# A change to a kernel

A Trainium2 kernel in raw Bass. Each change is traced through the code before it is run; then its result is given, and at the end why.

## The inputs

From the reference program:

~~~python
D_MODEL = 1024
BATCH = 1
SEQ = 512
DEPTH = 2
HEAD_DIM = 64
N_EVEN = (DEPTH + 1) // 2
N_ODD = DEPTH // 2
A_HEADS = D_MODEL // (4 * HEAD_DIM)
B_HEADS = D_MODEL // (2 * HEAD_DIM)
IDX_HEADS = 8
IDX_DIM = 64
TOPK_MAX = 256
C_HEADS = D_MODEL // HEAD_DIM
C_KV_HEADS = C_HEADS // 4
WINDOW = 128
FFN_HIDDEN = ((8 * D_MODEL // 3 + 255) // 256) * 256
Q_BLOCK = 128
NORM_EPS = 1e-6
EVEN_SIZES = (A_HEADS * 2 * HEAD_DIM,
              A_HEADS * 2 * HEAD_DIM,
              A_HEADS * 2 * HEAD_DIM,
              B_HEADS * HEAD_DIM,
              HEAD_DIM,
              HEAD_DIM,
              IDX_HEADS * IDX_DIM,
              IDX_DIM,
              IDX_HEADS)
EVEN_COLS = sum(EVEN_SIZES)
ODD_SIZES = (C_HEADS * HEAD_DIM, C_KV_HEADS * HEAD_DIM, C_KV_HEADS * HEAD_DIM)
ODD_COLS = sum(ODD_SIZES)
N_MIXERS = 2
N_A_LAYERS = (DEPTH + N_MIXERS - 1) // N_MIXERS
N_B_LAYERS = DEPTH // N_MIXERS
SSM_EXPAND = 2
D_INNER = SSM_EXPAND * D_MODEL
def setup_inputs(seed=0):
    out = dict(first_inputs(seed))
    for name, value in second_inputs(seed + 1).items():
        if name != "x":
            out[name + "_2"] = value
    return out
def setup_inputs(seed=0):
    import zlib
    import numpy as np
    out = dict(_drawn_inputs(seed))
    spreads = {}
    factors = {'norm_mix': 2.715,
     'norm_ffn': 4.725,
     'qn_a': 8.0,
     'kn_a': 8.0,
     'lam_q1': 5.867,
     'lam_k1': 8.0,
     'lam_q2': 5.776,
     'lam_k2': 8.0,
     'subln_a': 8.0,
     'qn_b': 8.0,
     'kn_b': 8.0,
     'qn_c': 8.0,
     'kn_c': 8.0,
     'sinks_c': 45.48,
     'cv_norm_2': 68.178,
     'cv_b_pw1_2': 162.968,
     'cv_dw_b_2': 200.0,
     'cv_ln_b_2': 114.229,
     'cv_b_pw2_2': 83.731,
     'ssm_norm_2': 5.618,
     'ssm_conv_b_2': 8.0,
     'ssm_d_2': 57.224,
     'ssm_gate_norm_2': 8.0,
     'cv_ln_g_2': 48.234,
     'ffn_norm_2': 6.909}
    for name, (base, spread) in spreads.items():
        noise = np.random.default_rng([zlib.crc32(name.encode()), seed]).standard_normal(out[name].shape)
        drawn = base * np.exp(spread * noise) if base else spread * noise
        out[name] = __import__('jax').numpy.asarray(drawn.astype(out[name].dtype))
    for name, factor in factors.items():
        out[name] = (out[name] * factor).astype(out[name].dtype)
    return out
~~~

## The kernel

This version passes the check below. Parts that the changes do not touch are left out, as marked.

~~~python
import math
from contextlib import ExitStack
import concourse.bass as bass
from concourse import mybir
ALU = mybir.AluOpType
ACT = mybir.ActivationFunctionType
AX_X = mybir.AxisListType.X
F32 = mybir.dt.float32
F32R = mybir.dt.float32r
P = 128
S = 512
NT = S // P
D = 1024
DC = D // P
HD = 64
F = 2816
FC = F // P
SLOT_W = 256
SLOT_K = 8
A_HEADS, B_HEADS, I_HEADS, C_HEADS, KV_HEADS = 4, 8, 8, 16, 4
TOPK = 128
DI = 2048
# ... lines 23 to 33 left out
AQ, AK, AV, BQ, BK, BV, IQ, IK, IW = 0, 512, 1024, 1536, 2048, 2112, 2176, 2688, 2752
# ... lines 35 to 41 left out
    at, out = 0, {}
# ... lines 43 to 49 left out
def stack_rows():
    at = 0
    for name, n in [("ada_b", 96), ("norm_mix", 16), ("c", 8), ("qk_gain", 6)]:
# ... lines 53 to 55 left out
    at = 128
# ... lines 57 to 63 left out
    at = 256
# ... lines 65 to 68 left out
    ROWS["dw_w"] = 384
stack_rows()
# ... lines 71 to 89 stand in the diff
    order = [("n0", 0, 1), ("even", 13, 13), ("n1", 0, 1), ("n2", 0, 1), ("n3", 0, 1),
             ("n4", 0, 1), ("n5", 0, 1), ("n6", 0, 1), ("ln", 8, 1), ("n7", 0, 1)]
    if sublayers < 8:
        order = order[:order.index((f"n{sublayers}", 0, 1))]
    z = r = 0
    squares, roots = {}, {}
    for name, n, m in order + [("n8", 0, 1)]:
# ... lines 97 to 100 left out
def build(nc, t, out, sublayers=8):
    with ExitStack() as ctx:
# ... lines 103 to 105 left out
        def place(name, shape, dt=F32, offset=None):
            nbytes = 4
            for n in shape[1:]:
                nbytes *= n
            if offset is None:
                offset = base[0]
                base[0] += (nbytes + 31) // 32 * 32
            return nc.alloc_sbuf_tensor_at(name, shape, dt, offset=offset)
# ... lines 114 to 123 left out
        ident = place("ident", [P, P])
# ... lines 125 to 128 left out
        after = place("after", [P, P])
# ... lines 130 to 134 left out
        mod = place("mod", [P, 96])
        cond = place("cond", [P, DC])
# ... lines 137 to 159 left out
        def in_big(name, shape, kb, dt=F32):
            nbytes = 4
            for n in shape[1:]:
                nbytes *= n
            assert kb * KB + nbytes <= big_size, name
            return place(name, shape, dt, offset=big + int(kb * KB))
        x_tok = in_big("x_tok", [P, NT, D], 0)
        rows = in_big("rows", [P, NSTACK, P], 16)
        lam_row = in_big("lam_row", [1, 4, HD], 20)
        lam_prod = in_big("lam_prod", [1, 2, HD], 21)
# ... lines 170 to 177 stand in the diff
        iq = in_big("iq", [P, 4, S], 24)
        bk = in_big("bk", [P, S], 32)
# ... lines 180 to 185 left out
        neg = [in_big(f"neg{j}", [P, 2, S], (68, 84)[j]) for j in range(2)]
        prob = [in_big(f"prob{j}", [P, 2, S], 72 + 4 * j) for j in range(3)]
# ... lines 188 to 194 stand in the diff
        eps_col = {1e-6: place("eps6", [P, 1]), 1e-5: place("eps5", [P, 1])}
        subln_col = place("subln_col", [P, 1])
# ... lines 197 to 232 left out
        bank = [ctx.enter_context(nc.psum_tensor(f"bank{j}", [P, S], F32)) for j in range(8)]
# ... lines 234 to 241 left out
        ada_full = {kb: sem(f"ada_full{kb}") for kb in ADA_EARLY}
        ada_used = sem("ada_used")
        ada_copied = sem("ada_copied")
        ada_col = sem("ada_col")
        ada_added = sem("ada_added")
# ... lines 247 to 289 left out
        idx_summed = sem("idx_summed")
# ... lines 291 to 410 left out
        def dense(d):
            g, r = divmod(d // 2, 5)
# ... lines 413 to 422 left out
        SQ_BASE, ROOT_BASE = square_counts(n_sub)
        block = ctx.enter_context(nc.Block())
        ORDER = ["even", "out0", "gu0", "down0", "odd", "out1", "gu1", "down1", "ssm", "ssm_out", "gu2", "down2",
# ... lines 426 to 433 left out
        def col_range(name, j, n):
# ... lines 435 to 444 stand in the diff
        LATE = {5: 0, 7: 1}
# ... lines 446 to 449 left out
        def ssm_loads(sp, load_slot):
# ... lines 451 to 453 left out
            for g in range(MG):
                at = n + 1 + 5 * g
                for j in range(2):
                    c0 = DI + S * g + SLOT_W * j
                    load_slot(at + j, [(0, w[:, c0:c0 + SLOT_W])])
                c0 = 2 * DI + P * g
                load_slot(at + 2, [(0, w[:, c0:c0 + P]), (P, w[:, c0 + S:c0 + S + P])])
                for j in range(2):
                    c0 = S * g + SLOT_W * j
                    load_slot(at + 3 + j, [(0, w[:, c0:c0 + SLOT_W])])
# ... lines 464 to 466 left out
        def _(sp):
            def row128(ap):
                return ap.rearrange("(r p) -> r p", p=P)
            def load_rows(stack, row, src, signal=params_later):
                n = src.shape[0]
                sp.dma_start(rows[row:row + n, stack, 0:src.shape[1]], src).then_inc(signal, 16)
            load_rows(0, ROWS["c"], row128(t["c"][0]), params_in)
            sp.dma_start(x_tok[:], t["x"][0].rearrange("(t p) d -> p t d", p=P)).then_inc(params_in, 16)
            load_rows(0, ROWS["ada_b"], t["ada_b"].rearrange("l (r p) -> (l r) p", p=P), params_in)
            load_rows(0, ROWS["norm_mix"], t["norm_mix"].rearrange("l (r p) -> (l r) p", p=P), params_in)
            for j, name in enumerate(["qn_a", "kn_a", "qn_b", "kn_b", "qn_c", "kn_c"]):
                r = ROWS["qk_gain"] + j
                sp.dma_start(rows[r:r + 1, 0, :].rearrange("o (a d) -> o a d", a=2),
                             t[name].unsqueeze(1).to_broadcast([1, 2, HD])).then_inc(params_in, 16)
            def later_loads():
                load_rows(1, ROWS["norm_ffn"] - 128, t["norm_ffn"].rearrange("l (r p) -> (l r) p", p=P))
                load_rows(1, ROWS["ffn_norm"] - 128, t["ffn_norm_2"].rearrange("l (r p) -> (l r) p", p=P))
                for name, src in [("cv_norm", "cv_norm_2"), ("cv_b_pw1", "cv_b_pw1_2"), ("cv_dw_b", "cv_dw_b_2"),
                                  ("cv_ln_g", "cv_ln_g_2"), ("cv_ln_b", "cv_ln_b_2"), ("cv_b_pw2", "cv_b_pw2_2"),
                                  ("ssm_norm", "ssm_norm_2"), ("ssm_conv_b", "ssm_conv_b_2")]:
                    load_rows(1, ROWS[name] - 128, row128(t[src][0]))
# ... lines 488 to 495 left out
            def bcast_loads():
                sp.wait_ge(ada_used, 1)
                for j, name in enumerate(["lam_q1", "lam_k1", "lam_q2", "lam_k2"]):
                    sp.dma_start(lam_row[0:1, j, :], t[name]).then_inc(bcast_in, 16)
                for dst, name in [(sink_row, "sinks_c"), (dtb_row, "ssm_dt_bias_2"), (alog_row, "ssm_a_log_2"),
                                  (dskip_row, "ssm_d_2")]:
                    sp.dma_start(dst[:], t[name].partition_broadcast(P)
                                 if len(t[name].shape) == 1 else t[name][0].partition_broadcast(P)).then_inc(bcast_in, 16)
            def load_slot(n, parts):
                if n >= 2:
                    sp.wait_ge(w_split, 2 * (n - 1))
# ... lines 507 to 522 stand in the diff
                def gate_up(i):
                    for j, w in enumerate((wg, wu)):
                        sp.wait_ge(w_split, i * 4 + 2 * (n0 + j - 1))
                        sp.dma_start(w_raw[(n0 + j) % 2][:], w.rearrange("(k p) m -> p k m", p=P)[
                            :, :, bass.ds(i * SLOT_W, SLOT_W)]).then_inc(w_full[(n0 + j) % 2], 16)
                with sp.Fori(0, FC // 2) as i:
                    gate_up(i)
                n0 = SLOT[f"down{f}"]
                with sp.Fori(0, 2) as i:
                    for j in range(6):
                        g, k0 = divmod(j, 3)
                        nk = 8 if k0 < 2 else FC - 16
                        sp.wait_ge(w_split, i * 12 + 2 * (n0 + j - 1))
                        sp.dma_start(w_raw[(n0 + j) % 2][:, 0:nk, :],
                                     wd.rearrange("(k p) m -> p k m", p=P)[
                                         :, 8 * k0:8 * k0 + nk, bass.ds(i * 2 * SLOT_W + g * SLOT_W, SLOT_W)]
                                     ).then_inc(w_full[(n0 + j) % 2], 16)
            we = t["w_in_even"][0]
            even = [[(0, we[:, BK:BK + HD]), (64, we[:, BK:BK + HD]), (128, we[:, IK:IK + HD]), (192, we[:, IK:IK + HD])],
# ... lines 542 to 562 stand in the diff
                load_swiglu(0)
            if n_sub > 2:
# ... lines 565 to 575 left out
            if n_sub > 4:
                ssm_loads(sp, load_slot)
            if n_sub > 5:
                load_swiglu(2)
            if n_sub > 6:
                for j in range(4):
                    for q, c0 in enumerate((256 * j, D + 256 * j)):
                        load_slot(SLOT["cv"] + 2 * j + q, [(0, t["cv_w_pw1_2"][0][:, c0:c0 + 256])])
# ... lines 584 to 587 left out
            sp.wait_ge(out_copied, DC)
            for i in range(NT):
                sp.dma_start(out[0, P * i:P * i + P, :], y_out[:, i, :]).then_inc(out_dma, 16)
            sp.wait_ge(out_dma, 16 * NT)
# ... lines 592 to 602 left out
        def scan_pool(pool):
# ... lines 604 to 606 left out
            def low_half(d):
                n, m = n0 + 3 + d // 2, d % 2
                half = slice(P * m, P * m + P)
# ... lines 610 to 657 left out
        def _(pool):
            step = [0]
            def then(ins):
                step[0] += 1
                ins.then_inc(consts, 1)
                pool.wait_ge(consts, step[0])
            then(pool.memset(ident[:], 0.0))
            then(pool.affine_select(out=ident[:], in_=ident[:], compare_op=ALU.not_equal, fill=1.0, base=0,
                                    pattern=[[-1, P]], channel_multiplier=1))
            then(pool.memset(ones[:], 1.0))
# ... lines 668 to 676 stand in the diff
            then(pool.iota(dist_win[:], pattern=[[-1, 2 * P]], base=P, channel_multiplier=1, allow_small_or_imprecise_dtypes=True))
            then(pool.affine_select(out=upto[:], in_=upto[:], compare_op=ALU.is_ge, fill=0.0, base=0,
                                    pattern=[[1, P]], channel_multiplier=-1))
            then(pool.affine_select(out=after[:], in_=after[:], compare_op=ALU.is_gt, fill=0.0, base=0,
                                    pattern=[[-1, P]], channel_multiplier=1))
            then(pool.affine_select(out=dist[:], in_=dist[:], compare_op=ALU.is_ge, fill=BIG, base=S - P,
                                    pattern=[[-1, S]], channel_multiplier=1))
            then(pool.affine_select(out=dist_win[:], in_=dist_win[:], compare_op=ALU.is_ge, fill=BIG, base=P,
                                    pattern=[[-1, 2 * P]], channel_multiplier=1))
            then(pool.affine_select(out=dist_win[:], in_=dist_win[:], compare_op=ALU.is_gt, fill=BIG, base=0,
                                    pattern=[[1, 2 * P]], channel_multiplier=-1))
            assert step[0] == N_CONSTS, step[0]
            def odd_units():
                n0, U = SLOT["odd"], O_UNITS
                def low_half(j):
                    n, m = o_slot(j)
                    n += 2
                    half = slice(P * m, P * m + P)
                    pool.wait_ge(w_rounded, 2 * n + m + 1)
                    pool.tensor_tensor(w_lo[n % 2][:, :, half], w_raw[n % 2][:, :, half], w_hi[n % 2][:, :, half].bitcast(F32),
                                       ALU.subtract).then_inc(w_split, 1)
                def even_out(u):
# ... lines 699 to 702 left out
                    pool.tensor_tensor(p, p, pinv[:, e:e + 2].unsqueeze(2).to_broadcast([P, 2, w]), ALU.mult).then_inc(o_evened, 1)
# ... lines 704 to 708 left out
            def low_part(n, parity, nk, width):
                for m in range(2):
                    half = slice(width // 2 * m, width // 2 * m + width // 2)
                    pool.wait_ge(w_rounded, n * 2 + (m + 1))
                    pool.tensor_tensor(w_lo[parity][:, 0:nk, half], w_raw[parity][:, 0:nk, half],
                                       w_hi[parity][:, 0:nk, half].bitcast(F32), ALU.subtract).then_inc(w_split, 1)
# ... lines 715 to 783 left out
        def ssm_pe(pe, take, freed, one_cm, slot_cm, h_chunk, follows):
# ... lines 785 to 792 left out
            def turn(d):
# ... lines 794 to 796 left out
                src = tmp[d % 2] if kind == "x" else b_cm[g % 2]
# ... lines 798 to 1052 left out
        def _(pe):
            freed = [None] * 8
            def take(b, by, count):
                if freed[b] is not None:
                    pe.wait_ge(*freed[b])
                freed[b] = (by, count)
                return bank[b]
# ... lines 1060 to 1114 left out
            def norm_sums(nn):
# ... lines 1116 to 1123 left out
                for i in range(NT):
                    tok = slice(P * i, P * i + P)
# ... lines 1126 to 1128 left out
            def spread(nn):
                pe.wait_ge(rinv_ready, ROOT_BASE[f"n{nn}"] + 1)
                take(4, h_scaled, H_BASE[nn] + DC)
                for i in range(NT):
                    ins = pe.matmul(bank[4][:, P * i:P * i + P], norm_col[:, i:i + 1].to_broadcast([P, P]), ident[:],
                                    start=True, stop=True)
                ins.then_inc(rinv_spread, 1)
            def h_chunk(nh):
                def wait(k):
                    if nh in LATE:
                        pe.wait_ge(xg_ready, DC * LATE[nh] + k + 1)
# ... lines 1140 to 1167 stand in the diff
            pe.transpose(bank[5][:, 0:n], rows[0:n, 0, :], ident[0:n, 0:n]).then_inc(rows_t, 1)
            freed[5] = (cols_ready, 1)
            for c in range(DC):
                take(c % 4, x_ready, c + 1)
                for i in range(NT):
                    ins = pe.transpose(bank[c % 4][:, P * i:P * i + P], x_tok[:, i, P * c:P * c + P], ident[:])
                ins.then_inc(x_t, 1)
# ... lines 1175 to 1184 stand in the diff
                pe.wait_ge(params_later, 16 * N_LATER_LOADS)
                take(5, cols_ready, NSTACK)
                for s in range(1, NSTACK):
                    n = STACK_ROWS[s]
                    ins = pe.transpose(bank[5][:, P * (s - 1):P * (s - 1) + n], rows[0:n, s, :], ident[0:n, 0:n])
# ... lines 1190 to 1193 left out
            def project(parts, nh, base_slot, qk_sq0, qk_root0, qk0, plain0, after_slot=None, mid_slot=None):
# ... lines 1195 to 1273 left out
            def swiglu(f, nh, then_norm):
# ... lines 1275 to 1284 left out
                def gate_up(i):
                    for j, (by, c0) in enumerate((gate_freed, (gated, m0 + AHEAD))):
                        pe.wait_ge(by, i * 2 + c0)
# ... lines 1288 to 1314 left out
            def attention():
# ... lines 1316 to 1328 left out
                def turn(n):
                    diff, i, q, w = att_unit(n)
                    pe.wait_ge(p_scaled, n + 1)
                    src = prob[n % 3]
# ... lines 1333 to 1363 left out
                def tile_back(k):
                    pe.wait_ge(yb_scaled, k + 1)
                    take(5, yb_ready, k + 1)
                    for c in range(4):
# ... lines 1368 to 1375 stand in the diff
                        turn(s - LAG)
# ... lines 1377 to 1379 left out
                    elif n < N_UNITS and n % 4 == 3 and n >= 0:
# ... lines 1381 to 1389 stand in the diff
                w = P * (i + 1)
                take(b, idx_relu, v + 1)
                lo = HD * (h % 2)
# ... lines 1393 to 1399 stand in the diff
                    pe.wait_ge(plain_copied, 7)
                    for v in range(4 * (s - 4), 4 * (s - 4) + 4):
# ... lines 1402 to 1409 stand in the diff
            out_project(SLOT["out0"], 8, lambda k: h_hi[:, k, :], lambda k: h_lo[:, k, :],
# ... lines 1411 to 1433 left out
        def ssm_act(act, round_half):
# ... lines 1435 to 1438 left out
            act.activation(root[0][:], bank[7][:], ACT.Copy).then_inc(dt_cm_in, 1)
# ... lines 1440 to 1453 left out
            def copy_out(d):
# ... lines 1455 to 1459 left out
                act.activation(out_, bank[3][:].rearrange("p (i q) -> p i q", q=P), ACT.Copy).then_inc(conv_copied, 1)
# ... lines 1461 to 1521 left out
        def odd_act(act, round_half):
            n0, U = SLOT["odd"], O_UNITS
            def square(j):
# ... lines 1525 to 1529 left out
                if j >= KV_HEADS:
                    act.activation(cq[:, j - 4, :], bank[O_BANK[j]][:], ACT.Copy, scale=qk_gain[:, 4:5]).then_inc(o_copied, 1)
# ... lines 1532 to 1555 left out
            def copy_turned(u):
# ... lines 1557 to 1560 left out
                act.activation(o_pt[i][:, 0:w // P, :, hp % 2, :].rearrange("p b t q -> p t b q"),
                               bank[5][:, 0:2 * w].rearrange("p (t b q) -> p t b q", t=2, q=P), ACT.Copy).then_inc(o_ptcopied, 1)
            def round_y(u):
# ... lines 1564 to 1567 left out
                act.activation(oy_hi[:, 2 * g:2 * g + 2, P * i:P * i + P], bank[2][:, 0:2 * P].rearrange("p (h q) -> p h q", q=P),
                               ACT.Copy).then_inc(o_yhi, 1)
# ... lines 1570 to 1602 left out
        def _(act):
            chain = [0]
            def link(ins):
                chain[0] += 1
                ins.then_inc(act_chain, 1)
                act.wait_ge(act_chain, chain[0])
# ... lines 1609 to 1613 left out
            def round_half(n, m):
# ... lines 1615 to 1617 left out
                half = slice(half_w * m, half_w * m + half_w)
# ... lines 1619 to 1624 left out
                act.activation(w_hi[n % 2][:, 0:nk, half], w_raw[n % 2][:, 0:nk, half], ACT.Copy).then_inc(w_rounded, 1)
# ... lines 1626 to 1631 left out
            def gained(nn, c0, c1):
# ... lines 1633 to 1635 left out
                for c in range(c0, c1):
                    act.activation(h_hi[:, c, :], x_cm[:, c, :], ACT.Copy, scale=col(name, at + c)).then_inc(xg_rounded, 1)
# ... lines 1638 to 1665 left out
            def project(parts, base_slot, sq0, root0, qk0, dests, after_slot=None, mid_slot=None):
# ... lines 1667 to 1679 left out
                for s, part in enumerate(parts):
# ... lines 1681 to 1694 left out
                    for m in range(2):
                        b = (2 * s + m) % 4
                        act.wait_ge(w_used, 2 * n + m + 1)
                        if part[m] in ("q", "qk"):
# ... lines 1699 to 1702 left out
                            if part[m] == "q":
                                to, g = (bq[:, qk - 1, :], 2) if qk <= 4 else (aq[:, qk - 5, :], 0)
                                act.activation(to, bank[b][:], ACT.Copy, scale=qk_gain[:, g:g + 1]).then_inc(q_copied, 1)
# ... lines 1706 to 1719 left out
            def attention():
                def turned_copy(n):
                    diff, i, q, w = att_unit(n)
                    act.wait_ge(p_turned, n + 1)
                    if diff:
                        if n >= 2:
                            act.wait_ge(pv_done, n - 1)
                        act.activation(prob_t[n % 2][:, 0:w], bank[4][:, 0:w], ACT.Copy).then_inc(pt_copied, 1)
# ... lines 1728 to 1755 left out
                def dsa_high(d):
                    i = DSA_TILES[d]
                    act.wait_ge(pv_done, N_DIFF + d + 1)
                    act.activation(h_hi[:, 4:8, P * i:P * i + P], bank[6][:].rearrange("p (c q) -> p c q", q=P), ACT.Copy
                                   ).then_inc(y_rounded, 1)
# ... lines 1761 to 1770 stand in the diff
                        square_y((s - 8) // 4)
                    if s == 22:
# ... lines 1773 to 1779 left out
            def swiglu(f, nn, then_norm):
                m0, n0 = FC * f, SLOT[f"gu{f}"]
                def round_in_loop(i, j, m):
                    par = (n0 + j) % 2
                    half = slice(P * m, P * m + P)
# ... lines 1785 to 1787 left out
                    act.activation(w_hi[par][:, :, half], w_raw[par][:, :, half], ACT.Copy).then_inc(w_rounded, 1)
                with act.Fori(0, FC // 2) as i:
# ... lines 1790 to 1798 left out
                    for q in range(2):
                        round_in_loop(i, 1, q)
                        act.wait_ge(gated, i * 2 + (m0 + q + 1 + AHEAD))
                        act.activation(a_hi[:, bass.ds(i * 2 + q, 1), :], tmp[q][:].unsqueeze(1), ACT.Copy
                                       ).then_inc(a_rounded, 1)
                round_and_square(SLOT[f"down{f}"], 3, then_norm)
            def round_slots(base, n):
                for j in range(n):
# ... lines 1807 to 1818 stand in the diff
                act.wait_ge(x_t, c + 1)
                act.activation(x_cm[:, c, :], bank[c % 4][:], ACT.Copy).then_inc(x_ready, 1)
            norm_squares(0)
            rms("n0", (x_sq_summed, 1), D, NORM_EPS[0])
            round_slots(-2, 2)
            norm(0)
            def even_dest(s, m):
                if s == 0:
                    act.activation(ik[:], bank[1][:], ACT.Copy).then_inc(plain_copied, 1)
                elif s == 1:
                    if m == 0:
                        act.activation(score[:, 0, :], bank[2][:], ACT.Copy).then_inc(bv_cm_in, 1)
                elif s in (2, 3):
                    if s == 2 and m == 0:
                        act.wait_ge(bv_turned, 1)
                        v = bank[3][:].rearrange("p (i w) -> p i w", i=NT)
                        act.activation(bv[:], v[:, :, 0:HD], ACT.Copy).then_inc(plain_copied, 1)
                        act.activation(iw[:], v[:, :, P - I_HEADS:P], ACT.Copy, scale=I_HEADS ** -0.5
                                       ).then_inc(plain_copied, 1)
                    c = 2 * (s - 2) + m
                    act.activation(iq[:, c, :], bank[(2 * s + m) % 4][:], ACT.Copy).then_inc(plain_copied, 1)
                else:
                    v = bank[(2 * s + m) % 4][:].rearrange("p (i w) -> p i w", i=2)
# ... lines 1842 to 1848 stand in the diff
                if not 4 <= s < 10:
                    return
                for v in range(4 * (s - 4), 4 * (s - 4) + 4):
                    i, h = idx_units[v]
                    act.wait_ge(idx_summed, v + 1)
                    if v >= 2:
                        act.wait_ge(idx_added, v - 1)
                    w = P * (i + 1)
# ... lines 1857 to 1864 stand in the diff
            round_and_square(SLOT["out0"], 1, follows(1))
            if n_sub > 1:
# ... lines 1867 to 1882 left out
            if n_sub > 6:
# ... lines 1884 to 1911 left out
                for c in range(DC):
# ... lines 1913 to 1916 left out
                    act.activation(ln_hi[:, c, :], stage[c % 4][:], ACT.Copy).then_inc(h_rounded, 1)
# ... lines 1918 to 1922 left out
        def ssm_dve(dve, link):
# ... lines 1924 to 1926 left out
            dve.tensor_tensor(dt_tok[:], bank[6][:].rearrange("p (i w) -> p i w", i=NT)[:, :, P - MH:P], bc_tile(dtb_row[:]),
                              ALU.add).then_inc(dt_step, 1)
# ... lines 1929 to 1965 left out
            def weights(u):
                for q in range(2):
# ... lines 1968 to 1970 left out
                    dve.tensor_tensor(e, e, cb_mask[u % 2][:].unsqueeze(1).to_broadcast([P, 4, P]), ALU.mult).then_inc(mix_ready, 1)
# ... lines 1972 to 1985 left out
            def carry_state(u):
# ... lines 1987 to 1996 left out
                else:
                    dve.tensor_tensor(state[:], state[:], bank[4][:], ALU.add).then_inc(st_done, 1)
# ... lines 1999 to 2039 left out
        def cv_dve(dve, link):
# ... lines 2041 to 2043 left out
            def own_taps(c):
# ... lines 2045 to 2056 left out
                dve.tensor_tensor(v, bank[6 + c % 2][:], v, ALU.add).then_inc(taps_done, 1)
            def glu_pair(j):
                for c in (2 * j, 2 * j + 1):
                    dve.wait_ge(sig_done, c + 1)
                    dve.scalar_tensor_tensor(out=u_pad[:, c, pad:pad + S], in0=bank[c % 2][:], scalar=col("cv_b_pw1", c),
                                             in1=tmp[c % 2][:], op0=ALU.add, op1=ALU.mult).then_inc(glu_done, 1)
# ... lines 2063 to 2070 left out
            for c in range(DC):
                dve.scalar_tensor_tensor(out=v_cm[:, c, :], in0=bank[4][:], scalar=-1.0 / D, in1=v_cm[:, c, :],
                                         op0=ALU.mult, op1=ALU.add).then_inc(centred, 1)
# ... lines 2074 to 2142 left out
        def _(dve):
            chain = [0]
            def link(ins):
                chain[0] += 1
                ins.then_inc(dve_chain, 1)
                dve.wait_ge(dve_chain, chain[0])
            def rinv_recip(nn):
                dve.wait_ge(root_done, ROOT_BASE[f"n{nn}"] + 1)
# ... lines 2151 to 2177 left out
            def norm(nn):
# ... lines 2179 to 2182 left out
                def low_chunk(c, src):
                    if nn < 4:
                        return dve.scalar_tensor_tensor(
                            out=h_lo[:, c, :], in0=src[:], scalar=mod[:, SHIFT_COL[nn] + c:SHIFT_COL[nn] + c + 1],
                            in1=h_hi[:, c, :].bitcast(F32), op0=ALU.add, op1=ALU.subtract)
                    return dve.tensor_tensor(h_lo[:, c, :], src[:], h_hi[:, c, :].bitcast(F32), ALU.subtract)
                norm_scale(rinv_cols(nn), scale_chunk, low_chunk)
            def final_norm():
# ... lines 2191 to 2196 left out
                    if c >= 2:
                        out_copy(c - 2)
# ... lines 2199 to 2211 stand in the diff
                dve.wait_ge(rinv_ready, r + 1)
                dve.scalar_tensor_tensor(out=dst, in0=bank[b][:], scalar=g, in1=root[r % 2][:], op0=ALU.mult, op1=ALU.mult
                                         ).then_inc(qk_normed, 1)
            def add_squares(nn, c0, c1):
                for c in range(max(c0, 1), min(c1, DC - 1)):
# ... lines 2217 to 2219 left out
                    dve.tensor_tensor(tmp[0][:], tmp[0][:], sq[c % 2][:], ALU.add).then_inc(x_sq_added, 1)
            def gained_low(nn, c0, c1):
                name, at = NORM_GAIN[nn]
                for c in range(c0, c1):
# ... lines 2224 to 2226 left out
            def x_add(x0, gates, then_norm, bias=False, last_slots=lambda m: 0):
                for m in range(4):
                    if m >= 1:
                        add_squares(then_norm, 2 * m - 2, 2 * m)
                    for q in range(2):
                        c = 2 * m + q
                        dve.wait_ge(w_used, 2 * last_slots(m) + q + 1)
                        dve.scalar_tensor_tensor(out=x_cm[:, c, :], in0=bank[c % 4][:], scalar=gates(c), in1=x_cm[:, c, :],
                                                 op0=ALU.add if bias else ALU.mult, op1=ALU.add).then_inc(x_ready, 1)
# ... lines 2236 to 2238 left out
            def swiglu(f, gate, nn=None):
# ... lines 2240 to 2269 left out
                for m in range(4):
                    if m >= 1:
                        add_squares(then_norm, 2 * m - 2, 2 * m)
                    for q in range(2):
                        c = 2 * m + q
                        dve.wait_ge(w_used, 2 * (n0 + 3 * m + 2) + q + 1)
                        if gate is None:
                            dve.tensor_tensor(x_cm[:, c, :], bank[c % 4][:], x_cm[:, c, :], ALU.add).then_inc(x_ready, 1)
                        else:
                            dve.scalar_tensor_tensor(out=x_cm[:, c, :], in0=bank[c % 4][:], scalar=mod[:, gate + c:gate + c + 1],
                                                     in1=x_cm[:, c, :], op0=ALU.mult, op1=ALU.add).then_inc(x_ready, 1)
# ... lines 2281 to 2285 left out
            dve.tensor_copy(cols[:, 0:n], bank[5][:, 0:n]).then_inc(cols_ready, 1)
            dve.wait_ge(cols_ready, 1)
# ... lines 2288 to 2294 stand in the diff
            for j in range(6):
                ins = dve.tensor_scalar(qk_gain[:, j:j + 1], col("qk_gain", j), -(HD ** -0.5) if j % 2 == 0 else 1.0, None,
                                        ALU.mult)
            link(ins)
            def later_params():
# ... lines 2300 to 2303 left out
                dve.tensor_reduce(lam_sum[:], lam_prod[:], AX_X, ALU.add).then_inc(lam_s, 1)
                dve.wait_ge(lam_s, 3)
                link(dve.tensor_tensor(lam_val[:], lam_exp[0:1, 1:2], lam_exp[0:1, 0:1], ALU.subtract))
                dve.tensor_scalar(lam_val[:], lam_val[:], -LAM_INIT, None, ALU.add).then_inc(lam_s, 1)
# ... lines 2308 to 2315 left out
                link(dve.tensor_scalar(neg_sink[:], sink_row[:], -1.0, None, ALU.mult))
            dve.wait_ge(ada_added, ADA_FIRST)
# ... lines 2318 to 2325 left out
            idx_units = [(i, h) for i in range(1, NT) for h in range(I_HEADS)]
# ... lines 2327 to 2396 left out
            def attention():
# ... lines 2398 to 2400 left out
                def bias(n):
# ... lines 2402 to 2406 left out
                    jq, c0 = q_cols(n)
# ... lines 2408 to 2441 left out
                for s in range(ATT_STEPS):
# ... lines 2443 to 2453 left out
                    if s in (29, 31, 33, 35):
# ... lines 2455 to 2463 stand in the diff
            dve.wait_ge(gains_ready, 2)
            x_add(8, lambda c: mod[:, 16 + c:17 + c], 1, last_slots=lambda m: SLOT["out0"] + m)
# ... lines 2466 to 2468 left out
            if n_sub > 2:
                norm(2)
                odd_dve(dve, link)
                x_add(24, lambda c: mod[:, 64 + c:65 + c], 3, last_slots=lambda m: SLOT["out1"] + m)
# ... lines 2473 to 2475 left out
            if n_sub > 4:
                norm(4)
                ssm_dve(dve, link)
                for m in range(4):
                    if m >= 1:
                        add_squares(5, 2 * m - 2, 2 * m)
                    for q in range(2):
                        c = 2 * m + q
                        dve.wait_ge(w_used, 2 * (SLOT["ssm_out"] + OUT_LAST[m]) + q + 1)
                        dve.tensor_tensor(x_cm[:, c, :], bank[c % 4][:], x_cm[:, c, :], ALU.add).then_inc(x_ready, 1)
# ... lines 2486 to 2518 left out
~~~

## The check

Each version is built for the chip and then run in the instruction-level simulator with its race detector on. The run must end, and the outputs must be finite and agree with the reference within bounds. A version can fail by a data race, a semaphore race, a deadlock, NaN or inf, wrong values, a read of memory that it has not written, or a refusal by the build. The simulator fills memory that was never written with NaN and refuses most reads of bytes that still belong to an earlier tile. The race detector takes semaphore waits and drains, with what follows from them, as order. Queue order serves between TensorE's matmuls and transposes, except in the row-tile case below; on another engine it does not order a compute instruction's write after an earlier compute instruction's read, whatever the distance. It also counts as data races, when nothing orders them, two engines on one PSUM bank and 32-partition quadrant, reads included; two matmuls from different row tiles of one tiling mode into one bank and quadrant; and two Pool instructions in which different Q7 cores both read or both write the same 16 partitions, the cores being counted from each operand's start partition. A wait on an engine's compute instruction covers its earlier compute instructions. Most reads of SBUF or PSUM bytes last written under another tensor's name are refused, padding included.

## Change 1, to the kernel above

~~~diff
--- before.py
+++ after.py
@@ -71,19 +71,20 @@
 NSTACK = 5
 N_FIRST_LOADS = 10
 N_LATER_LOADS = 16
-ADA_BLOCKS, ADA_FIRST, ADA_PROJ = 24, 4, 16
+ADA_TILES, ADA_W = 8, 1024
+ADA_BLOCKS, ADA_FIRST, ADA_PROJ = 12, 2, 8
 ADA_EARLY = [20, 46, 50, 72, 76, 80, 84, 24, 28, 32, 36, 40, 56, 60, 64, 68]
 ADA_MIDDLE = [46, 50, 72, 76, 80, 84]
 ADA_LATE = [46, 50, 24, 28]
 def ada_places():
     order = list(ADA_EARLY)
-    while len(order) < 4 * ADA_PROJ:
-        order.append(ADA_MIDDLE[(len(order) - 4 * ADA_FIRST) % len(ADA_MIDDLE)])
-    while len(order) < 4 * ADA_BLOCKS:
-        order.append(ADA_LATE[(len(order) - 4 * ADA_PROJ) % len(ADA_LATE)])
+    while len(order) < ADA_TILES * ADA_PROJ:
+        order.append(ADA_MIDDLE[(len(order) - ADA_TILES * ADA_FIRST) % len(ADA_MIDDLE)])
+    while len(order) < ADA_TILES * ADA_BLOCKS:
+        order.append(ADA_LATE[(len(order) - ADA_TILES * ADA_PROJ) % len(ADA_LATE)])
     return order
 ADA_PLACES = ada_places()
-N_CONSTS = 20
+N_CONSTS = 15
 AHEAD = 2
 STACK_ROWS = [ROWS["rows0"], ROWS["rows1"], ROWS["rows2"], 128, (TAPS - 16) * DC]
 def square_counts(sublayers):
@@ -170,8 +171,8 @@
         lam_sum = in_big("lam_sum", [1, 2], 22)
         lam_exp = in_big("lam_exp", [1, 2], 22.5)
         lam_val = in_big("lam_val", [1, 1], 23)
-        ada_w = {kb: in_big(f"ada_w{kb}", [P, 4, SLOT_W], kb) for kb in ADA_EARLY}
-        ada_row = in_big("ada_row", [P, 2 * SLOT_W], 54)
+        ada_w = {kb: in_big(f"ada_w{kb}", [P, ADA_W], kb) for kb in ADA_EARLY}
+        ada_row = in_big("ada_row", [P, ADA_W // 4], 54)
         aq = in_big("aq", [P, 4, S], 0)
         ak = in_big("ak", [P, 4, S], 8)
         bq = in_big("bq", [P, 4, S], 16)
@@ -188,7 +189,6 @@
         prob_t = [in_big(f"prob_t{j}", [P, S], 56 + 2 * j) for j in range(2)]
         pt_at = {0: (8, 10), 1: (0, 4), 2: (36, 56), 3: (0, 8)}
         prob_tt = {i: [in_big(f"prob_tt{i}_{j}", [P, i + 1, 4, P], pt_at[i][j]) for j in range(2)] for i in range(NT)}
-        ada_pick = place("ada_pick", [P, 1])
         spare = place("spare", [P, 1])
         norm_col = place("norm_col", [P, NT])
         stage = tmp + sq
@@ -435,10 +435,13 @@
             r = ROWS[name] + j
             return cols[:, r:r + n]
         idx_units = [(i, h) for i in range(1, NT) for h in range(I_HEADS)]
-        def ada_half(g, half):
-            v = 2 * g + half
+        def ada_tile(v):
             kb = ADA_PLACES[v]
             return kb, [u for u in range(v) if ADA_PLACES[u] == kb]
+        def ada_columns_of(ap):
+            return ap.rearrange("p (j c) -> p c j", c=2)
+        def ada_turned():
+            return bank[7][:, ADA_W // 4:ADA_W // 2].rearrange("p (c j r) -> p c j r", c=2, j=4)[:, :, :, 0]
         def h_made():
             return H_BASE[8]
         H_BASE = {0: 0, 1: 8, 2: 16, 3: 24, 4: 32, 6: 40, "ln": 48, 8: 56}
@@ -507,16 +510,15 @@
                 for at, src in parts:
                     sp.dma_start(w_raw[n % 2][:, 0:src.shape[0] // P, at:at + src.shape[1]],
                                  src.rearrange("(k p) m -> p k m", p=P)).then_inc(w_full[n % 2], 16)
-            def load_ada(g):
-                l, c0 = divmod(g * SLOT_W, 6 * D)
-                for half in range(2):
-                    buf, users = ada_half(g, half)
-                    if users:
-                        sp.wait_ge(ada_used, users[-1] + 1)
-                    if 2 * g + half >= 4 * ADA_PROJ and buf in (24, 28):
-                        sp.wait_ge(idx_summed, len(idx_units))
-                    src = t["ada_w"][l, 512 * half:512 * half + 512, c0:c0 + SLOT_W]
-                    sp.dma_start(ada_w[buf][:], src.rearrange("(k p) m -> p k m", p=P)).then_inc(ada_full[buf], 16)
+            def load_ada(v):
+                b, k = divmod(v, ADA_TILES)
+                l, c0 = divmod(b * ADA_W, 6 * D)
+                buf, users = ada_tile(v)
+                if users:
+                    sp.wait_ge(ada_used, users[-1] + 1)
+                if v >= ADA_TILES * ADA_PROJ and buf in (24, 28):
+                    sp.wait_ge(idx_summed, len(idx_units))
+                sp.dma_start(ada_w[buf][:], t["ada_w"][l, P * k:P * k + P, c0:c0 + ADA_W]).then_inc(ada_full[buf], 16)
             def load_swiglu(f):
                 wg, wu, wd = FFN_W[f]
                 n0 = SLOT[f"gu{f}"]
@@ -542,21 +544,21 @@
                     [(0, we[:, BV:BV + P - I_HEADS]), (P - I_HEADS, we[:, IW:IW + I_HEADS])]]
             for c0 in (IQ, BQ, AQ, AK, AV):
                 even += [[(0, we[:, c0 + 256 * j:c0 + 256 * j + 256])] for j in range(2)]
-            for g in range(5):
-                load_ada(g)
+            for v in range(10):
+                load_ada(v)
             for n in range(2):
                 load_slot(n, even[n])
-            for g in range(5, 2 * ADA_FIRST):
-                load_ada(g)
+            for v in range(10, ADA_TILES * ADA_FIRST):
+                load_ada(v)
             even += [[(0, t["w_out"][0][:, 256 * m:256 * m + 256])] for m in range(4)]
             for n in range(N_EVEN):
                 load_slot(n + 2, even[n + 2])
                 if n == 0:
                     later_loads()
-                for g in range(2):
-                    load_ada(2 * ADA_FIRST + 2 * n + g)
-            for g in range(2 * ADA_PROJ, 2 * ADA_BLOCKS):
-                load_ada(g)
+                for v in range(4):
+                    load_ada(ADA_TILES * ADA_FIRST + 4 * n + v)
+            for v in range(ADA_TILES * ADA_PROJ, ADA_TILES * ADA_BLOCKS):
+                load_ada(v)
             for m in range(2, 4):
                 load_slot(SLOT["out0"] + m, even[SLOT["out0"] + m])
             if n_sub > 1:
@@ -668,9 +670,6 @@
             then(pool.memset(head_ones[:], 0.0))
             then(pool.memset(head_ones[0:HD, 0:HD], 1.0))
             then(pool.memset(head_ones[HD:P, HD:P], 1.0))
-            then(pool.memset(ada_pick[:], 0.0))
-            for j in range(4):
-                then(pool.memset(ada_pick[32 * j:32 * j + 1, :], 1.0))
             then(pool.memset(upto[:], 1.0))
             then(pool.memset(after[:], 1.0))
             then(pool.iota(dist[:], pattern=[[-1, S]], base=S - P, channel_multiplier=1, allow_small_or_imprecise_dtypes=True))
@@ -1140,28 +1139,25 @@
                     else:
                         pe.wait_ge(h_ready, H_BASE[nh] + k + 1)
                 return wait
-            def ada_rows(g, half):
-                buf, users = ada_half(g, half)
-                if g % 2 == 0 and half == 0:
-                    take(7, ada_copied, g // 2 + 1)
-                    if g >= 2:
-                        pe.wait_ge(ada_added, g // 2)
+            def ada_rows(v):
+                b, k = divmod(v, ADA_TILES)
+                buf, users = ada_tile(v)
+                w = ADA_W // 4
+                if k == 0:
+                    take(7, ada_copied, b + 1)
                 pe.wait_ge(ada_full[buf], 16 * (len(users) + 1))
-                at = SLOT_W * (g % 2)
                 for j in range(4):
-                    ins = pe.matmul(bank[7][32 * j:32 * j + 32, at:at + SLOT_W],
-                                    cond[:, 4 * half + j:4 * half + j + 1].to_broadcast([P, 32]), ada_w[buf][:, j, :],
-                                    start=half == 0, stop=half == 1)
+                    ins = pe.matmul(bank[7][32 * j:32 * j + 32, 0:w], cond[:, k:k + 1].to_broadcast([P, 32]),
+                                    ada_w[buf][:, w * j:w * j + w], start=k == 0, stop=k == ADA_TILES - 1)
                 ins.then_inc(ada_used, 1)
             def ada_columns(b):
                 pe.wait_ge(ada_copied, b + 1)
-                for j in range(4):
-                    ins = pe.matmul(bank[7][:, j:j + 1], ada_row[:, P * j:P * j + P], ada_pick[:], start=True, stop=True)
+                if b >= 1:
+                    pe.wait_ge(ada_added, b)
+                for c in range(2):
+                    at = ADA_W // 4 + P * c
+                    ins = pe.transpose(bank[7][:, at:at + P], ada_row[:, P * c:P * c + P], ident[:])
                 ins.then_inc(ada_col, 1)
-            def ada_block(b):
-                for g in (2 * b, 2 * b + 1):
-                    for half in range(2):
-                        ada_rows(g, half)
             pe.wait_ge(consts, 2)
             pe.wait_ge(params_in, 16 * N_FIRST_LOADS)
             n = STACK_ROWS[0]
@@ -1175,10 +1171,11 @@
             pe.wait_ge(consts, N_CONSTS)
             pe.wait_ge(cond_ready, 1)
             for b in range(ADA_FIRST):
-                if b == 2:
+                if b == 1:
                     norm_sums(0)
-                ada_block(b)
-                if b == 2:
+                for k in range(ADA_TILES):
+                    ada_rows(ADA_TILES * b + k)
+                if b == 1:
                     spread(0)
                 ada_columns(b)
             def later_rows():
@@ -1368,8 +1365,8 @@
                         ins = pe.transpose(bank[5][:, P * c:P * c + P], y_raw[k][:, P * c:P * c + P], ident[:])
                     ins.then_inc(y_turned, 1)
                 for s in range(ATT_STEPS):
-                    if s % 3 == 0 and s // 3 <= ADA_BLOCKS - ADA_PROJ:
-                        ada_columns(ADA_PROJ + s // 3 - 1)
+                    if s % 6 == 0 and s // 6 <= ADA_BLOCKS - ADA_PROJ:
+                        ada_columns(ADA_PROJ + s // 6 - 1)
                     if s < N_UNITS:
                         scores(s)
                     if LAG <= s < N_UNITS + LAG:
@@ -1381,9 +1378,9 @@
                         dsa_values((n - N_DIFF) // 4)
                     if s in (27, 29, 31, 33):
                         tile_back((s - 27) // 2)
-                    if s % 3 < 2 and s // 3 < ADA_BLOCKS - ADA_PROJ:
-                        for half in range(2):
-                            ada_rows(2 * (ADA_PROJ + s // 3) + s % 3, half)
+                    if s % 3 < 2 and s // 6 < ADA_BLOCKS - ADA_PROJ:
+                        for v in range(2):
+                            ada_rows(ADA_TILES * ADA_PROJ + 4 * (s // 3) + 2 * (s % 3) + v)
             def index_scores(v):
                 i, h = idx_units[v]
                 b = 5 + v % 2
@@ -1393,7 +1390,8 @@
                 pe.matmul(bank[b][:, 0:w], iq[lo:lo + HD, h // 2, P * i:P * i + P], ik[lo:lo + HD, 0:w],
                           start=True, stop=True).then_inc(idx_summed, 1)
             def after_even(s):
-                ada_block(ADA_FIRST + s)
+                for v in range(4):
+                    ada_rows(ADA_TILES * ADA_FIRST + 4 * s + v)
                 if s == 2:
                     later_rows()
                 if 4 <= s < 10:
@@ -1402,8 +1400,10 @@
                         index_scores(v)
             EVEN_PARTS = [("qk", "plain"), ("bv",), ("plain", "plain"), ("plain", "plain"), ("q", "q"), ("q", "q"),
                           ("q", "q"), ("q", "q"), ("qk", "qk"), ("qk", "qk"), ("tok", 256), ("tok", 256)]
-            project(EVEN_PARTS, 0, 0, SQ_BASE["even"], ROOT_BASE["even"], 0, 0, after_even,
-                    lambda s: ada_columns(ADA_FIRST + s - 1))
+            def within_even(s):
+                if s % 2 == 0:
+                    ada_columns(ADA_FIRST + s // 2 - 1)
+            project(EVEN_PARTS, 0, 0, SQ_BASE["even"], ROOT_BASE["even"], 0, 0, after_even, within_even)
             attention()
             freed[7] = (ada_added, ADA_BLOCKS)
             follows = lambda k: k if n_sub > k else 8
@@ -1761,10 +1761,10 @@
                 for s in range(ATT_STEPS):
                     if LAG <= s < N_UNITS + LAG:
                         turned_copy(s - LAG)
-                    if s % 3 == 0 and s // 3 <= ADA_BLOCKS - ADA_PROJ:
-                        ada_take(ADA_PROJ + s // 3 - 1)
-                    if s % 3 == 2 and s // 3 < ADA_BLOCKS - ADA_PROJ:
-                        ada_copy(ADA_PROJ + s // 3)
+                    if s % 6 == 0 and s // 6 <= ADA_BLOCKS - ADA_PROJ:
+                        ada_take(ADA_PROJ + s // 6 - 1)
+                    if s % 6 == 5 and s // 6 < ADA_BLOCKS - ADA_PROJ:
+                        ada_copy(ADA_PROJ + s // 6)
                     if s < N_UNITS:
                         exps(s)
                     if s in (8, 12, 16, 20):
@@ -1807,12 +1807,13 @@
                     for m in range(2):
                         round_half(base + j + 2, m)
             def ada_copy(b):
-                act.wait_ge(ada_used, 4 * b + 4)
+                act.wait_ge(ada_used, ADA_TILES * (b + 1))
                 act.wait_ge(ada_col, b)
-                act.activation(ada_row[:], bank[7][:], ACT.Copy).then_inc(ada_copied, 1)
+                act.activation(ada_row[:], bank[7][:, 0:ADA_W // 4], ACT.Copy).then_inc(ada_copied, 1)
             def ada_take(b):
                 act.wait_ge(ada_col, b + 1)
-                act.activation(mod[:, 4 * b:4 * b + 4], bank[7][:, 0:4], ACT.Copy).then_inc(ada_added, 1)
+                act.activation(ada_columns_of(mod[:, ADA_TILES * b:ADA_TILES * b + ADA_TILES]), ada_turned(), ACT.Copy
+                               ).then_inc(ada_added, 1)
             act.wait_ge(cols_ready, 1)
             act.activation(cond[:], col_range("c", 0, DC), ACT.Silu).then_inc(cond_ready, 1)
             for c in range(DC):
@@ -1842,7 +1843,8 @@
                     act.activation(av[:, 2 * m:2 * m + 2, 256 * (s - 10):256 * (s - 10) + 256], v, ACT.Copy
                                    ).then_inc(plain_copied, 1)
             def index_relu(s):
-                ada_copy(ADA_FIRST + s)
+                if s % 2 == 1:
+                    ada_copy(ADA_FIRST + s // 2)
                 if s == 2:
                     act.wait_ge(lam_s, 2)
                     act.activation(lam_exp[:], lam_sum[:], ACT.Exp).then_inc(lam_s, 1)
@@ -1857,8 +1859,10 @@
                     act.activation(neg[0][:, v % 2, 0:w], bank[5 + v % 2][:, 0:w], ACT.Relu, scale=HD ** -0.5
                                    ).then_inc(idx_relu, 1)
             EVEN = [("qk", "plain"), ("bv",), ("plain", "plain"), ("plain", "plain")] + [("q", "q")] * 4 + [("qk", "qk")] * 2 + [("tok",), ("tok",)]
-            project(EVEN, 0, SQ_BASE["even"], ROOT_BASE["even"], 0, even_dest, index_relu,
-                    lambda s: ada_take(ADA_FIRST + s - 1))
+            def within_even(s):
+                if s % 2 == 0:
+                    ada_take(ADA_FIRST + s // 2 - 1)
+            project(EVEN, 0, SQ_BASE["even"], ROOT_BASE["even"], 0, even_dest, index_relu, within_even)
             act.wait_ge(w_used, 2 * N_EVEN)
             attention()
             follows = lambda k: k if n_sub > k else 8
@@ -2199,13 +2203,13 @@
                 out_copy(DC - 2)
                 out_copy(DC - 1)
             def ada_copy(b):
-                dve.wait_ge(ada_used, 4 * b + 4)
+                dve.wait_ge(ada_used, ADA_TILES * (b + 1))
                 dve.wait_ge(ada_col, b)
-                dve.tensor_copy(ada_row[:], bank[7][:]).then_inc(ada_copied, 1)
+                dve.tensor_copy(ada_row[:], bank[7][:, 0:ADA_W // 4]).then_inc(ada_copied, 1)
             def ada_add(b):
                 dve.wait_ge(ada_col, b + 1)
-                dve.tensor_tensor(mod[:, 4 * b:4 * b + 4], bank[7][:, 0:4], col_range("ada_b", 4 * b, 4), ALU.add
-                                  ).then_inc(ada_added, 1)
+                dve.tensor_tensor(ada_columns_of(mod[:, ADA_TILES * b:ADA_TILES * b + ADA_TILES]), ada_turned(),
+                                  ada_columns_of(col_range("ada_b", ADA_TILES * b, ADA_TILES)), ALU.add).then_inc(ada_added, 1)
             def qk_norm(j, r, b, g, dst):
                 dve.wait_ge(root_done, r + 1)
                 dve.reciprocal(root[r % 2][:], root[r % 2][:]).then_inc(rinv_ready, 1)
@@ -2288,7 +2292,7 @@
             dve.wait_ge(cond_ready, 1)
             add_squares(0, 1, DC - 1)
             for b in range(ADA_FIRST):
-                if b == 2:
+                if b == 1:
                     rinv_recip(0)
                 ada_copy(b)
                 ada_add(b)
@@ -2455,9 +2459,9 @@
                         back_low((s - 29) // 2)
             attention()
             dve.wait_ge(ada_added, ADA_BLOCKS)
-            late = slice(4 * ADA_FIRST, 4 * ADA_BLOCKS)
-            link(dve.tensor_tensor(mod[:, late], mod[:, late], col_range("ada_b", 4 * ADA_FIRST, 4 * (ADA_BLOCKS - ADA_FIRST)),
-                                   ALU.add))
+            late = slice(ADA_TILES * ADA_FIRST, ADA_TILES * ADA_BLOCKS)
+            link(dve.tensor_tensor(mod[:, late], mod[:, late],
+                                   col_range("ada_b", ADA_TILES * ADA_FIRST, ADA_TILES * (ADA_BLOCKS - ADA_FIRST)), ALU.add))
             make_gain(1, 32, "norm_ffn", 0)
             make_gain(2, 48 + 8, "norm_mix", 8)
             make_gain(3, 48 + 32, "norm_ffn", 8).then_inc(gains_ready, 1)
~~~

### Trace

1. Hunks, in order.
 - Constants: 24 blocks of 512 columns become 12 of 1024, eight `[P, 1024]` tiles each. `N_CONSTS` goes from 20 to 15.
 - Placement: `ada_w` has a new shape. `ada_row` shrinks to `[P, 256]`. `ada_pick` is gone.
 - Helpers: `ada_tile`, `ada_columns_of`, `ada_turned` (bank 7, columns 256:512).
 - SP: `load_ada(v)` and its loops; semaphores `ada_used`, `ada_full`.
 - Pool: five memsets removed.
 - PE: `ada_rows(v)` writes bank 7 columns 0:256. `ada_columns(b)` transposes into 256:512. The `ada_added` wait moves from the former to the latter. The first loop, attention, `after_even` and `within_even` follow.
 - ACT: `ada_copy`, `ada_take`, and their step numbers.
 - DVE: `ada_copy`, `ada_add`, `b == 1`, the late slice.

2. Constants and places. The removed memsets are one plus four, so 20 - 5 = 15 agrees. `ADA_EARLY` has 16 entries = 8·2. The list grows to 64, then to 96. A tile is 1024·4 = 4 KiB, as 4·256·4 was. `ada_row` takes 1 KiB at 54, within its old 2 KiB. No space grows.

3. Loads. v = 0..9, two weight slots, then v = 10..15: all first uses, with no `users`. For n = 0, v = 16..19. v = 16 is at place 46, whose earlier user is v = 1, so the wait is `ada_used >= 2`, which tile 1 of block 0 meets. The last n = 11 gives v = 60..63, then 64..95. v = 66 (place 24) waits for all the index sums, as before. Does SP starve PE? PE uses the tiles in increasing v, and each load waits only for a lower v; closed.

4. Arithmetic of a block. For k = 0..7, four matmuls put `cond[:, k]` times columns 256j..256j+255 into partitions 32j..32j+31, columns 0:256, with `start=k == 0`. Partition 32j then holds the whole sum over 1024 rows, so no pick is needed. The transpose of `ada_row[:, 128c:128c+128]` puts element (r, 128c+q) at partition q, column 256+128c+r. `ada_turned()` takes r = 32j: value 256j+128c+q, which is mod column 8b+2j+c. `ada_columns_of` maps (c, j) to 2j+c. The two agree, and for `col_range` too. Every access has four or fewer dims and starts at partition 0.

5. Could a transpose clear `has_written` inside an open group? The Trainium skill's PSUM page states that a first matmul clears the bits of the whole bank on the quadrants it writes, not only its own columns. A transpose inside a block's eight tiles would thus break the sum. First loop: columns(b) follows all eight tiles. Even projection: tiles 4s..4s+3 follow slot s, and columns run only at even s. At s = 2 columns(2) comes after tiles 16..23 of block 2 and before block 3's first tile 24, provided mid precedes after. The old pair of waits (`ada_added >= 4+s` in rows, columns(3+s) in mid) needs that same order. At s = 0 the call would repeat columns(1), just as the old lambda would repeat columns(3); the call site is in left-out lines, so the guard is not printed. Attention: s = 0 gives tiles 64, 65; s = 1 gives 66, 67; s = 3 gives 68, 69; s = 4 gives 70, 71; columns(8) at s = 6 precedes tile 72. The last, s = 22, gives 94, 95, and columns(11) is at s = 24. No group is split.

6. Counts. `ada_copy(b)` waits `ada_used >= 8(b+1)`: 8 for b = 0, 64 for b = 7, 96 for b = 11. ACT copies at odd s in even (blocks 2..7) and at s = 5, 11, 17, 23 (8..11). Takes fall at s = 0, 6, 12, 18, 24 for 7..11, matching PE. `mod` columns 0:16 come from the first two blocks with bias, and 16:96 get it late. The totals match.

7. `ada_row` reuse. `ada_copy(b)` waits `ada_col >= b`, so the transposes of block b-1 have read it. `ada_columns(b)` waits `ada_copied >= b+1` before reading and `ada_added >= b` before overwriting 256:512. Those two are ordered.

8. Bank 7 between blocks. The old `ada_rows` held `if g >= 2: pe.wait_ge(ada_added, g // 2)`, so a new block's matmuls came after the read of the previous columns. The new one has only `take(7, ada_copied, b + 1)`, which waits on the previous entry, `ada_copied >= b`. Is `ada_turned()` of block b-1 still being read by DVE or ACT when the first matmul of block b writes 0:256? The columns are disjoint, but both are in bank 7 and all four quadrants. The same PSUM page makes disjoint columns of one bank and quadrant collide, and the check counts them as a race, reads included.

9. First case, b = 1. PE: `ada_columns(0)` raises `ada_col` to 1, then `norm_sums(0)`, then tile 8 with `ada_copied >= 1` (already met) and `ada_full`. DVE: `ada_add(0)` waits `ada_col >= 1` and reads bank 7, 256:512. Its `ada_added` increment is first awaited by PE in `ada_columns(1)`, after tiles 8..15. `spread(0)`, whose `rinv_ready` DVE posts after `ada_add(0)`, also follows those tiles. `norm_sums` is only partly printed, but the sums feed the root that `rinv_recip(0)` waits for, and the squares are added on DVE before the loop. No printed line orders the pair.

10. A middle case, attention s = 6. PE: `ada_columns(8)`, `scores(6)`, `turn(6 - LAG)`, and after them, behind left-out lines, tile 72. Its waits are `ada_copied >= 9`, reached at ACT's step 5, and the tile's DMA, whose wait is on `ada_used`. ACT step 6: `turned_copy`, then `ada_take(8)` reading bank 7, then `exps(6)`. For order PE would have to wait, directly or through others, on `ada_take(8)` itself or on a later ACT instruction, that is `exps(6)` or later; `turn` in the printed lines waits `p_scaled` for an older unit. At s = 0 the same holds for `ada_take(7)` against tile 64, before any unit is turned. The even projection at s = 2 may be ordered by left-out waits; that does not alter these two.

11. Remaining places. The DVE loop at b = 1 has `rinv_recip(0)` before `ada_copy(1)`; PE's `spread(0)` and `ada_columns(1)` come after its tiles, so there is no cycle. The removed `ada_pick` has no reader left in the printed lines.

12. Weighing. Indexing, counts and accumulation groups hold. The fault is the removed wait: TensorE starts the next block in bank 7 while VectorE (first loop) or ScalarE (attention) may still read the turned columns of that bank. The detector works from waits, so it should report this at block 1, or at latest in attention. A left-out wait, as in `norm_sums` or `scores`, could hide some of it. The forecast is a PSUM bank conflict reported as a data race.

Verdict before the run: it fails with a data race (chance of passing: 8 in 100).

### Result

The version failed with a data race.

~~~text
PsumBankConflict: PSUM bank conflict (core 0): DVE READ(bank7) and the earlier PE WRITE(bank7) both use PSUM bank 7, partitions 0-31, and nothing orders them: the earlier instruction is PE instruction #76 and engine DVE is only synchronized with PE instructions through #67.
Prior Instruction I-2224 :  PE Matmult wait:S[ada_full28]>=16 out=[dt.float32@bank7_set:[[512, 32], [1, 256]]] in=[dt.float32@ada_w28_106_set:[[1024, 128], [1, 256]], dt.float32@cond_67_set:[[8, 128], [0, 32]]] start_tensor_calc=True stop_tensor_calc=False tile_size=(128, 32) tile_position=(0, 0) 
Current Instruction I-14722 : DVE TensorTensor wait:S[ada_col]>=1 out=[dt.float32@mod_66_set:[[96, 128], [1, 2], [2, 4]]] in=[dt.float32@bank7_set+256:[[512, 128], [32, 8]], dt.float32@cols_65_set:[[640, 128], [1, 2], [2, 4]]] op=AluOpType.add  update:S[ada_added]++1
~~~

## Trying a fix

Steps 8 and 9 found this. PE #76 waits `ada_full28`, the place of tile 8, and writes partitions 0-31, so it is block 1's `j = 0` matmul. The DVE read with `ada_col>=1` is `ada_add(0)`. The repair must supply `ada_added >= b` before each block's first matmul, covering ACT's takes too.

~~~diff
--- before.py
+++ after.py
@@ -1146,4 +1146,6 @@
                 if k == 0:
                     take(7, ada_copied, b + 1)
+                    if b >= 1:
+                        pe.wait_ge(ada_added, b)
                 pe.wait_ge(ada_full[buf], 16 * (len(users) + 1))
                 for j in range(4):
~~~

Each block now starts in bank 7 only after the previous columns were read, by DVE or by ACT. The counts are reachable: `ada_add(0)` gives 1, `ada_take(2)` at slot 2 gives 3, and attention steps 0 and 6 give 8 and 9 from columns PE has already transposed. No cycle appears in printed lines. The remaining risks are the left-out call order and guard in `project`, or a fault hidden behind the first race. Chance of passing: 88 in 100.

The patched version passed the check.

The run confirms that the race is gone and that the new waits deadlock nothing in the simulator; the patched version was not run on a chip. It cures the fault, restoring the order of the old block start. It gives up the overlap of a block's first matmul with the read of the previous columns. The `ada_added` wait kept in `ada_columns` is now redundant on PE, since that block's first tile has already met it.

## Why change 1 failed

The rule that decides the case is one bank and one 32-partition quadrant, whatever the columns. It is in the check and on the Trainium skill's PSUM page, which measured TensorE writes overlapping VectorE reads, disjoint columns included, as `PSUM_COLLISION` with wrong data. On trn2 the error and wrong data are to be expected whenever the two overlap in time. Before the change, `if g >= 2: pe.wait_ge(ada_added, g // 2)` stood at the start of each block.

The trace in hindsight. The trace's forecast was right. Steps 8 and 9 decided it: the lost wait and the very pair reported. Step 3 is false in "each load waits only for a lower v": loads into 24 and 28 from v = 64 on also wait `idx_summed`, as the same step says of v = 66. Step 4 is false in "Every access ... starts at partition 0": the row matmuls write bank 7 from partition 32j, as the same step says. Step 5 is false in "tiles 4s..4s+3 follow slot s": they are 16+4s..16+4s+3, though its later tile numbers are right. The first run settles step 9's doubt about `norm_sums`: no left-out wait ordered the pair. Step 10's attention case against ACT, which passes over the left-out `scores`, was never reported on its own, so it is only likely; the patched version's wait covers it too. Step 5's order of mid and after calls rested on left-out lines; the pass of the patched version agrees with it.

To carry over. When a PSUM result moves to other columns of the bank that the next group writes, check that the group's first matmul is ordered, by its own wait or through others, after the other engine's read of that result, since disjoint columns of one bank and quadrant still collide.
